# A change to a kernel

A Trainium2 kernel in raw Bass. Each change is traced through the code before it is run; then its result is given, and at the end why.

## The inputs

From the reference program:

~~~python
D_MODEL = 1024
BATCH = 1
SEQ = 256
DEPTH = 2
GRID_W = 64
CTX_LEN = 256
D_MIX = D_MODEL
HEAD_DIM = 64
ATT_W = D_MIX // 2
N_HEADS = ATT_W // HEAD_DIM
N_KV_HEADS = 2
GQA_GROUP = N_HEADS // N_KV_HEADS
KV_W = N_KV_HEADS * HEAD_DIM
CONV_W = D_MIX // 4
FOUR_W = D_MIX - ATT_W - CONV_W
FOUR_HEADS = 4
FOUR_HEAD_DIM = FOUR_W // FOUR_HEADS
CONV_K = 31
WINDOW = 128
BLOCK = 128
ROPE_BASE = 10000.0
EPS = 1e-6
NEG_INF = -1e30
SPLITS = (ATT_W, KV_W, KV_W, ATT_W, CONV_W, CONV_W, CONV_W, FOUR_W, FOUR_W)
IN_W = ATT_W + 2 * KV_W + ATT_W + 3 * CONV_W + 2 * FOUR_W
DEPTH_2 = 1
ROPE_THETA = 10000.0
RMS_EPS = 1e-6
Q_BLOCK = 128
A_HEADS = 8
A_KV_HEADS = 2
IDX_HEADS = 4
IDX_DIM = 64
TOPK_MAX = 256
B_PATTERNS = ((128, 1), (512, 4), (2048, 16))
B_N_GROUPS = 3
B_HEADS = 8
MEM_LEN = 256
M_HEADS = 4
M_HEAD_DIM = 128
BRANCH_WIDTH = 512
N_BRANCHES = 3
MOE_GROUPS = 4
EXPERTS_PER_GROUP = 4
N_EXPERTS = 16
MOE_TOPK = 2
EXPERT_HIDDEN = 512
IN_WIDTH = 6212
def setup_inputs(seed=0):
    out = dict(first_inputs(seed))
    for name, value in second_inputs(seed + 1).items():
        if name != "x":
            out[name + "_2"] = value
    return out
def setup_inputs(seed=0):
    import zlib
    import numpy as np
    out = dict(_drawn_inputs(seed))
    spreads = {}
    factors = {'attn_sink': 8.0,
     'conv_b': 3.333,
     'conv_ln_g': 4.75,
     'conv_ln_b': 3.989,
     'b_four': 4.503,
     'g_mem_2': 8.0,
     'b_gate_2': 2.725,
     'b_group_2': 29.84,
     'b_sub_2': 43.792,
     'g_final_2': 7.774,
     'g_ffn_2': 6.942}
    for name, (base, spread) in spreads.items():
        noise = np.random.default_rng([zlib.crc32(name.encode()), seed]).standard_normal(out[name].shape)
        drawn = base * np.exp(spread * noise) if base else spread * noise
        out[name] = jnp.asarray(drawn.astype(out[name].dtype))
    for name, factor in factors.items():
        out[name] = (out[name] * factor).astype(out[name].dtype)
    return out
~~~

## The kernel

This version passes the check below. Parts that the changes do not touch are left out, as marked.

~~~python
from contextlib import ExitStack
import numpy as np
import concourse.bass as bass
from concourse import mybir
ALU = mybir.AluOpType
ACT = mybir.ActivationFunctionType
AX = mybir.AxisListType
F32 = mybir.dt.float32
P = 128
D = 1024
KT = D // P
SEQ = 256
TT = SEQ // P
DEPTH = 2
HEADS, KVH, HD = 8, 2, 64
# ... lines 16 to 22 left out
CB, CA, KK, VV, QQ, FU, GA, GC, GF = 0, 2, 4, 5, 6, 10, 12, 16, 18
IN1 = 20
AQ, AK, IQ, IK, BQ, BK, AV, BV = 0, 4, 5, 7, 8, 20, 35, 36
# ... lines 26 to 29 left out
AT = {t: t for t in ROPED2} | {MQ[i]: 32 + i for i in range(4)} | {MK + i: (37, 39, 36, 38)[i] for i in range(4)}
ADA = 24
ROPED1 = [KK, QQ, QQ + 1, QQ + 2, QQ + 3]
# ... lines 33 to 38 stand in the diff
LAG = {"l0": 2, "l1": 2, "abm": 2}
HELD = 6
TURNED = 6
ADA_BLOCKS = 4
ADA_CHUNKS = DEPTH * 6 // ADA_BLOCKS
FILLS = ([("gate", 0), ("gate", 1), ("ada", 1), ("gate", 2), ("gate", 3), ("ada", 2), ("gate", 4), ("gate", 5)],
         [("gate", t) for t in range(GATES)])
SEQUENCE = (("gate", 0, 0, 4), ("ada", 1, 0, 2), ("gate", 1, 0, 4), ("ada", 1, 2, 2), ("gate", 2, 0, 4), ("ada", 2, 0, 2),
# ... lines 47 to 50 left out
FILL_STEPS = ([*PIECES[0][:30], None, *PIECES[0][30:]],
              [*PIECES[1][:10], None, None, PIECES[1][10], None, None, None, PIECES[1][11]])
ADA_TURNS = {13: 1, 25: 2}
def fill_of(layer, what, x):
    n = ADA_BLOCKS + len(FILLS[0]) * layer + FILLS[layer].index((what, x))
    if layer:
        return n, n % 2, n - 1
    bank = 1 if what == "ada" or x == GATES - 1 else 0
# ... lines 59 to 66 stand in the diff
BASE = PADDED // UNIT
PAIR_UNITS = 12
PAIRS = N_EXP // 2
# ... lines 70 to 73 left out
CAP = 64
PASSES = SEQ // CAP
TABLE = PAIRS * PASSES
# ... lines 77 to 103 left out
N_C1 = _n
# ... lines 105 to 125 left out
    c0[:, slice(*C0["couple"])] = np.tile(e // 2, TT)
    tok = np.arange(SEQ)
    def rope(c, table, half, pos_of):
        d = i % 32
        freq = f(10000.0) ** (-np.arange(half, dtype=f) / f(half))
        ang = (pos_of[d // half][:, tok].astype(f) * freq[d % half][:, None]).astype(f)
        c[:, slice(*table["cos"])] = np.cos(ang)
        c[:, slice(*table["sin"])] = np.sin(ang) * np.where(i % HD < 32, -1, 1)[:, None]
# ... lines 134 to 156 left out
def build(nc, w_stream, ada_in, x_in, mem_in, cols_in, wfour_in, wsmall_in, c0_in, c1_in, c2_in, slots_in, mv_kept, mem_kept, slots, rows, out):
    ctx = ExitStack()
    with ctx:
        def sb(name, shape):
            return ctx.enter_context(nc.sbuf_tensor(name, shape, F32))
        def sem(name):
            return ctx.enter_context(nc.semaphore(name))
        ring = sb("ring", [P, SLOTS, UNIT, KT * P])
        X = sb("X", [P, 2, KT, SEQ])
        H = sb("H", [P, 2, KT, SEQ])
        PR = sb("PR", [P, 2 * IN1, SEQ])
        UN = sb("UN", [P, 4352])
        Y = sb("Y", [P, 16, SEQ])
        NB = sb("NB", [P, 2048])
        RS, RI, SA = (NB[:, n:n + 512] for n in (0, 512, 1024))
        RT = NB[:, 1536:2048].rearrange("p (b n) -> p b n", b=2)
        MOD = sb("MOD", [P, DEPTH, ADA, 2])
        MODF = MOD.rearrange("p l t s -> p (l t) s")
# ... lines 175 to 179 left out
        SP = sb("SP", [P, 4 * 772 + 4 * 768])
        S1 = SP[:, 0:HELD * 514].rearrange("p (b n) -> p b n", b=HELD)
        PT = SP[:, 4 * 772:].rearrange("p (b n) -> p b n", b=TURNED)
        SQ = sb("SQ", [P, 2, 512])
        c0 = sb("c0", [P, N_C0])
        CW = sb("CW", [P, 4096])
# ... lines 186 to 193 left out
        IW = sb("IW", [P, TT, 8])
# ... lines 195 to 207 left out
        P1 = PR.rearrange("p (t s) n -> p t s n", s=2)
        YB = Y.rearrange("p (t s) n -> p t s n", s=2)
        U = UN[:, 0:1144].rearrange("p (t s n) -> p t s n", t=2, s=2)
        CV = UN[:, 1144:2168].rearrange("p (t s n) -> p t s n", t=2, s=2)
        FT = UN[:, 2168:3192].rearrange("p (t n) -> p t n", t=4)
        VT = UN[:, 3192:3704].rearrange("p (t n) -> p t n", t=4)
# ... lines 214 to 223 left out
        MA = X1[:, 512:1024].rearrange("p (t n) -> p t n", t=TT)
        RL = X1[:, 1024:2048].rearrange("p (h n) -> p h n", h=4)
        IWT = RL[HD:HD + 4, 0, :]
        E1 = PR.rearrange("p t n -> p (t n)")
# ... lines 228 to 231 left out
        YS = E1[:, 4608:5632]
        SEL = E1[:, 5632:5888].rearrange("p (t n) -> p t n", t=TT)
        PX = E1[:, 5888:5888 + TT * EC].rearrange("p (t n) -> p t n", t=TT)
        MK1 = E1[:, 6032:6064].rearrange("p (t n) -> p t n", t=TT)
        CN = E1[:, 6064:6072]
        SW = X1[:, 0:256].rearrange("p (t n) -> p t n", t=TT)
        SWT = X1[:, 256:512]
# ... lines 239 to 244 stand in the diff
                             (UN[:, 4096:4352], (("is_top", 16), ("count", 16), ("first", 16), ("rest", 16), ("second", 16),
                                                 ("both", 16), ("top_1", 4), ("top_2", 4), ("w1", 1), ("w2", 1)))):
            n = 0
# ... lines 248 to 250 left out
        lin = [ctx.enter_context(nc.psum_tensor(f"lin{i}", [P, 512], F32)) for i in range(2)]
        aux = [ctx.enter_context(nc.psum_tensor(f"aux{i}", [P, 512], F32)) for i in range(2)]
        sc = ctx.enter_context(nc.psum_tensor("sc", [P, 2, 1024], F32))
# ... lines 254 to 264 left out
        mem_first, mem_scaled, first_ms, first_root, m_inverse, mod_ready, open_ready, open_taken, mv_stored, mv_in = (
            sem(n) for n in ("mem_first", "mem_scaled", "first_ms", "first_root", "m_inverse", "mod_ready", "open_ready",
                             "open_taken", "mv_stored", "mv_in"))
        unit_in = [sem(f"unit_in{i}") for i in range(SLOTS)]
# ... lines 269 to 282 left out
        x_in_s = [sem("x_in_lo"), sem("x_in_hi")]
        lin_ready, lin_taken = sem("lin_ready"), sem("lin_taken")
        aux_ready, aux_taken = sem("aux_ready"), sem("aux_taken")
        scores_ready, scores_taken = sem("scores_ready"), sem("scores_taken")
        bias_ready, probs_ready, sink_in = (sem(n) for n in ("bias_ready", "probs_ready", "sink_in"))
        fill_ready, fill_taken, gates_act, gated = (sem(n) for n in ("fill_ready", "fill_taken", "gates_act", "gated"))
        probs_scaled, gates_in = sem("probs_scaled"), sem("gates_in")
        silu_c, sinks_ready, pads_ready = sem("silu_c"), sem("sinks_ready"), sem("pads_ready")
        sq_ready, sq_added = sem("sq_ready"), sem("sq_added")
# ... lines 292 to 297 stand in the diff
        normed = {n: sem(f"normed_{n}") for n in NORMS}
        shifted = {n: sem(f"shifted_{n}") for n in ("l0", "l1")}
        four_ready, four_taken = sem("four_ready"), sem("four_taken")
        shifted_x, sc_zeroed = sem("shifted_x"), sem("sc_zeroed")
        route_a, route_b, places_from = sem("route_logits"), sem("route_exp"), sem("places_from")
        ffn_ms, ffn_root, logits_ready, logits_taken = (
            sem(n) for n in ("ffn_ms", "ffn_root", "logits_ready", "logits_taken"))
        rows_cleared, rows_in, rows_stored, gain_ready = (
            sem(n) for n in ("rows_cleared", "rows_in", "rows_stored", "gain_ready"))
# ... lines 307 to 319 left out
        def t0(name):
            return c0[:, slice(*C0[name])]
        def t1(name):
# ... lines 323 to 328 stand in the diff
        def item(q, ks, mask, vs, bank, scale, sink=None, to=None, qs=None):
            return dict(qs=qs or [q], ks=ks, mask=mask, vs=vs, bank=bank, scale=scale, sink=sink, to=to,
                        w=sum(k.shape[-1] for k in ks))
# ... lines 332 to 347 left out
        def branch_a():
            return [item(PR[rows, AT[AQ] + j, t * P:(t + 1) * P], [PR[rows, AT[AK], 0:P * (t + 1)]], MA[:, t, 0:P * (t + 1)],
                         [AVT[:, x, rows] for x in range(t + 1)], (rows, slice(0, P)), HD ** -0.5,
                         to=Y[:, j, t * P:(t + 1) * P])
# ... lines 352 to 384 left out
        turn = {}
        T_LAST = {}
        V_TURN = {}
        block = ctx.enter_context(nc.Block())
        @block.tensor
        def _(pe):
# ... lines 391 to 408 left out
            def frees(m):
                if at["owed"]:
                    at["owed"] -= 1
                    m.then_inc(unit_free, 1)
# ... lines 413 to 418 left out
            def block_of_weights():
# ... lines 420 to 425 left out
                return ring[:, u % SLOTS, b % UNIT, :].rearrange("p (k m) -> p k m", m=P)
            def product(dst, rhs, wait_k=None, order=range(KT)):
                w = block_of_weights()
                for n, k in enumerate(order):
                    if wait_k:
                        wait_k(n)
                    m = mm(dst, w[:, k, :], rhs(k), start=n == 0, stop=n == KT - 1)
# ... lines 433 to 438 stand in the diff
                if i < len(FILL_STEPS[layer]) and FILL_STEPS[layer][i]:
                    what, x, k0 = FILL_STEPS[layer][i]
                    n, b, taken = fill_of(layer, what, x)
                    bank = sc[:, b, 512:1024]
                    if k0 == 0:
                        pe.wait_ge(fill_taken, taken)
                        if n in (ADA_BLOCKS, ADA_BLOCKS + 2):
# ... lines 446 to 479 left out
            def projected_out(key, rhs, n, wait_k, order=range(KT)):
                for t in range(KT):
                    bank = aux_bank((*key, t))
                    product(bank[:, 0:n], rhs, wait_k if t == 0 else None, order).then_inc(aux_ready, 1)
# ... lines 484 to 636 left out
            for layer in range(DEPTH):
                L = f"l{layer}"
                ns = 2 if layer == 0 else 1
                for t in TILES1[4:] if layer == 0 else TILES1:
                    both = layer == 0 or t == KK
                    n = 512 if both else 256
                    rhs = (lambda k: H[:, 0:2, k, :]) if both else (lambda k: H[:, 0, k, :])
                    if t == GF + 1:
# ... lines 645 to 656 stand in the diff
                            (lambda k: pe.wait_ge(shifted[L], KT + k + 1)) if layer == 1 and t == KK else None).then_inc(lin_ready, 1)
                n = ns * SEQ
                pe.wait_ge(lin_taken, turn[L, "tok", 3] + 1)
                for s in range(ns):
                    bank = lin_bank((L, "dft", s))
# ... lines 662 to 680 left out
                bank = lin_bank((L, "var"))
                for t in range(2):
                    m = mm(bank[:, 0:n], t0("ones_c"), SQ[:, t, 0:n], start=t == 0, stop=t == 1)
                m.then_inc(lin_ready, 1)
                pe.wait_ge(roped, 5 * (layer + 1))
                pe.wait_ge(open_taken, 2)
# ... lines 687 to 694 stand in the diff
                if BV <= t < BV + 12:
                    if (t - BV) % 4 == 0:
                        token_tiles(("bv", (t - BV) // 4), [(HB[:, tt], 0, 512) for tt in range(TT)])
                    continue
                bank = lin_bank(("in2", t))
                product(bank[:, 0:SEQ], lambda k: H[:, 0, k, :],
# ... lines 701 to 979 left out
        def _(act):
            fn = nc.scalar.activation
            at = {"lin": 0, "sq": 0, "warm": 0}
            def take():
                n = at["lin"]
                at["lin"] += 1
                act.wait_ge(lin_ready, n + 1)
                return lin[n % 2]
            ropes = [0]
            def half_turned(bank):
                n = ropes[0]
                ropes[0] += 1
                if n >= 2:
                    act.wait_ge(roped, n - 1)
                for q in range(4):
                    r = q ^ 1
                    to = RT[32 * q:32 * q + 32, n % 2, :]
                    if len(bank.shape) == 3:
                        ins = fn(to.rearrange("p (two i) -> p two i", two=TT), bank[32 * r:32 * r + 32, :, :], ACT.Copy)
                    else:
                        ins = fn(to, bank[32 * r:32 * r + 32, 0:SEQ], ACT.Copy)
                return ins
# ... lines 1002 to 1017 left out
            def squares(name, src, ns, ready, between={}):
                squared_all(src, ns, ready, between)
                if KT in between:
                    between[KT]()
                for s in range(ns):
                    fn(RS[:, s * SEQ:(s + 1) * SEQ], take()[:, 0:SEQ], ACT.Sqrt, bias=col("eps")).then_inc(lin_taken, 1)
# ... lines 1024 to 1100 left out
            def memory_again():
                act.dma_start(H[:, 1, :, :].rearrange("p k n -> p (k n)"), mem_kept).then_inc(keys_in, 16)
            def copied_keys(layer):
# ... lines 1104 to 1114 stand in the diff
                        fn(H[:, s, k, :], H[:, s, k, :], ACT.Identity, bias=MOD[:, 1, k, s:s + 1],
                           scale=GS[:, k, s:s + 1]).then_inc(shifted[L], 1)
                if layer == 1:
                    copied_keys(0)
                for t in TILES1:
                    n = 2 if layer == 0 or t == KK else 1
# ... lines 1121 to 1125 left out
                    if t == GF + 1:
                        act.wait_ge(mv_stored, 16)
                        act.wait_ge(mem_stored, 16)
                        for s in range(2):
                            for tt in range(TT):
                                x, bank = s * TT + tt, take()
                                ins = fn(VT[:, x, :], bank[:, 0:P], ACT.Copy)
                                if s < ns:
                                    ins = fn(FT[:, x, :], bank[:, P:384], ACT.Copy)
# ... lines 1135 to 1141 stand in the diff
                            fn(WF[:, l, 1, :, :].rearrange("p f n -> p (f n)"), take()[:, :], ACT.Copy).then_inc(lin_taken, 1)
# ... lines 1143 to 1148 stand in the diff
                    if t in ROPED1:
                        ins = half_turned(bank)
                    ins.then_inc(lin_taken, 1)
                n = ns * SEQ
                for s in range(ns):
                    fn(CS[:, s, :, :].rearrange("p f n -> p (f n)"), take()[:, :], ACT.Copy).then_inc(lin_taken, 1)
                warm_up(ACT.Sqrt)
                fn(RS[:, 0:n], take()[:, 0:n], ACT.Sqrt, bias=col("eps")).then_inc(lin_taken, 1)
# ... lines 1157 to 1282 left out
            for tt in range(TT):
                act.wait_ge(f_inverse, tt + 1)
                act.wait_ge(gained, tt + 1)
                fn(XT[:, tt, 0:512], XG[:, tt, :], ACT.Copy, scale=RV[:, 0, tt:tt + 1]).then_inc(finished_lo, 1)
        @block.gpsimd
        def _(pool):
# ... lines 1289 to 1302 stand in the diff
            pool.wait_ge(tokens_in, 16)
            pool.wait_ge(rows_in, 1)
            for q in range(4):
# ... lines 1306 to 1325 left out
        def _(dve):
# ... lines 1327 to 1334 left out
            def take(key=None):
                n = at["aux"]
                assert key is None or turn[key] == n, (key, turn[key], n)
                at["aux"] += 1
                dve.wait_ge(aux_ready, n + 1)
                return aux[n % 2]
            def add_squares(ks, ns, total=SA):
                for k in ks:
                    if k < 1:
                        continue
                    n = (KT - 1) * at["sq"] + k
                    dve.wait_ge(sq_ready, KT * at["sq"] + k + 1)
                    if k > 1:
                        dve.wait_ge(sq_added, n - 1)
                    c = slice(0, ns * SEQ)
                    v.tensor_tensor(total[:, c], total[:, c] if k > 1 else SQ[:, 0, c], SQ[:, k % 2, c], ALU.add).then_inc(sq_added, 1)
                    if k == KT - 1:
                        at["sq"] += 1
# ... lines 1353 to 1365 left out
            def modulation(chunk):
                bank = take(("mod", chunk)).rearrange("p (c j s) -> p c j s", c=4, j=ADA_BLOCKS)
                tiles = slice(16 * chunk, 16 * (chunk + 1))
                for s in range(2):
                    ins = v.tensor_tensor(MODF[:, tiles, s].rearrange("p (j c) -> p c j", c=4), bank[:, :, :, s],
# ... lines 1371 to 1385 left out
            def gains(layer):
                for s in range(2):
                    v.scalar_tensor_tensor(out=GS[:, :, s], in0=MOD[:, layer, KT:2 * KT, s], scalar=1.0,
                                           in1=col(f"norm_g{layer}", 0, KT), op0=ALU.add, op1=ALU.mult).then_inc(gains_ready, 1)
            ropes = [0]
# ... lines 1391 to 1397 stand in the diff
                    cos, sin = by_parity(cos), by_parity(sin)
                step(v.tensor_tensor(rt, rt, sin, ALU.mult))
                n = step(v.tensor_tensor(y, y, cos, ALU.mult))
                after(n)
                v.tensor_tensor(x, x, RT[0:x.shape[0], b, :], ALU.add).then_inc(roped, 1)
            def attention(name, between=lambda i: None):
                items, lag = STAGES[name], LAG[name]
                n_pairs = len(items) // 2
# ... lines 1406 to 1436 left out
                        v.tensor_copy(it["to"], take()[:, 0:it["to"].shape[-1]]).then_inc(aux_taken, 1)
# ... lines 1438 to 1444 left out
            for layer in range(DEPTH):
                L = f"l{layer}"
                ns = 2 if layer == 0 else 1
                n = ns * SEQ
                if layer == 0:
# ... lines 1450 to 1459 left out
                    for b in range(ADA_BLOCKS):
# ... lines 1461 to 1465 left out
                        dve.wait_ge(normed[L], 4 * (b + 1))
                        for k in (2 * b, 2 * b + 1):
                            v.tensor_scalar(H[:, 0, k, :], H[:, 0, k, :], GS[:, k, 0:1], MOD[:, 0, k, 0:1],
                                            ALU.mult, ALU.add).then_inc(shifted_x, 1)
                        if b == 0:
                            dve.wait_ge(mem_root, 1)
                            inverted = step(v.reciprocal(RT[:, 1, :], RT[:, 0, :]))
                            dve.wait_ge(lin_ready, TT)
# ... lines 1474 to 1479 stand in the diff
                if layer == 0:
                    dve.wait_ge(open_taken, 2)
                else:
                    dve.wait_ge(lin_taken, turn[L, CA + 1] + 1)
# ... lines 1484 to 1488 left out
                def conv(n_taps):
                    for _ in range(min(n_taps, len(taps))):
                        k, t = taps.pop(0)
                        after(last[t])
                        w, u = col(f"conv_w{layer}", t * CONV_K + k), U[:, t, 0:ns, k:k + SEQ]
                        if k == 0:
                            ins = v.tensor_scalar(CV[:, t, 0:ns, :], u, w, col(f"conv_b{layer}", t), ALU.mult, ALU.add)
                        else:
                            ins = v.scalar_tensor_tensor(out=CV[:, t, 0:ns, :], in0=u, scalar=w, in1=CV[:, t, 0:ns, :],
                                                         op0=ALU.mult, op1=ALU.add)
                        if taps:
                            last[t] = step(ins)
                        else:
                            ins.then_inc(conv_done, 1)
# ... lines 1503 to 1511 stand in the diff
                    ins = v.tensor_tensor(CV[:, t, 0:ns, :], CV[:, t, 0:ns, :], bank[:, 0:n].rearrange("p (s n) -> p s n", s=ns), ALU.subtract)
                ins.then_inc(aux_taken, 1)
                dve.wait_ge(aux_taken, at["aux"])
                for t in range(2):
                    ins = v.tensor_tensor(SQ[:, t, 0:n].rearrange("p (s n) -> p s n", s=ns), CV[:, t, 0:ns, :], CV[:, t, 0:ns, :], ALU.mult)
                ins.then_inc(conv_sq, 1)
# ... lines 1518 to 1526 left out
                def conv_normed():
                    dve.wait_ge(lin_taken, turn[L, "var"] + 1)
                    after(step(v.reciprocal(RI[:, 0:n], RS[:, 0:n])))
                    for t in range(2):
                        ins = v.tensor_tensor(CV[:, t, 0:ns, :], CV[:, t, 0:ns, :], RI[:, 0:n].rearrange("p (s n) -> p s n", s=ns), ALU.mult)
                    ins.then_inc(conv_norm, 1)
                def between(p):
                    if p == 2:
                        conv_normed()
                    if layer == 0 and 2 * p - 1 in ADA_TURNS:
                        modulation(ADA_TURNS[2 * p - 1])
# ... lines 1538 to 1543 stand in the diff
                    if k in (4, 5):
                        dve.wait_ge(conv_act, 2 * layer + k - 3)
                    branch = CV[:, k - 4, 0:ns, :] if k in (4, 5) else YB[:, k, 0:ns, :]
                    v.tensor_tensor(YB[:, k, 0:ns, :], branch, P1[:, GA + k, 0:ns, :], ALU.mult).then_inc(gated, 1)
                attention(L, between)
# ... lines 1549 to 1563 stand in the diff
                dve.wait_ge(lin_taken, turn[name] + 1)
                after(step(v.reciprocal(RI[:, c], RS[:, c])))
                for k in range(KT):
                    v.scalar_tensor_tensor(out=dst[:, k, :], in0=X[:, 0, k, :], scalar=gain[:, k:k + 1], in1=RI[:, c],
                                           op0=ALU.mult, op1=ALU.mult).then_inc(normed[name], 1)
            dve.wait_ge(normed["fin1"], KT)
            for t in range(IN2):
# ... lines 1571 to 1576 left out
                    v.tensor_copy(AVT[:, :, :], take(("turn", ("in2", AV)))[:, 0:SEQ].rearrange("p (t n) -> p t n", t=TT)).then_inc(aux_taken, 1)
# ... lines 1578 to 1580 left out
                if t == BQ + 1:
                    rounds = []
                    for tt in range(TT):
# ... lines 1584 to 1586 left out
                        for h in range(4):
                            a = h % 2 * 512 + h // 2 * w
                            ins = v.tensor_scalar(RL[:, h, 0:w], sc[:, s % 2, a:a + w], 0.0, IW[:, tt, h:h + 1], ALU.max, ALU.mult)
# ... lines 1590 to 1686 left out
            link(v.tensor_tensor(RF["both"], RF["first"], RF["second"], ALU.add))
            v.tensor_tensor(by_group(MK1), by_group(RF["both"]), over_group(RF["group"]), ALU.mult).then_inc(places_from, 1)
# ... lines 1689 to 1705 left out
            link(v.tensor_reduce(RF["sum"], RF["e"][:, :, 0:4], AX.X, ALU.add))
            link(v.scalar_tensor_tensor(out=RF["sum"], in0=e2, scalar=1.0, in1=RF["sum"], op0=ALU.add, op1=ALU.mult))
# ... lines 1708 to 1711 left out
            link(v.tensor_tensor(RF["both"], RF["weight1"], RF["weight2"], ALU.add))
            link(v.tensor_tensor(by_group(CM), by_group(RF["both"]), over_group(RF["group"]), ALU.mult))
# ... lines 1714 to 1739 left out
            link(v.scalar_tensor_tensor(out=RW[:, 4, :], in0=RW[:, PASSES - 2, :], scalar=float(PAIRS), in1=t0("couple"),
                                        op0=ALU.mult, op1=ALU.add))
# ... lines 1742 to 1822 left out
def kernel(**inputs):
# ... lines 1824 to 1835 left out
    nothing = np.full(HD - len(iw), a["w_in_2"].shape[2])
# ... lines 1837 to 1851 left out
    ada = [ada_of(a["w_ada"], c) for c in range(1, ADA_CHUNKS)]
# ... lines 1853 to 1877 left out
    for name, key in (("g_mix", "g_mix_2"), ("g_mem", "g_mem_2"), ("g_ffn", "g_ffn_2"), ("b_gate", "b_gate_2")):
# ... lines 1879 to 1902 left out
    for name, x in (("w_stream", w_stream), ("ada_in", ada_in), ("x_in", x_in), ("mem_in", mem_in), ("cols_in", cols), ("wfour_in", wfour),
                    ("wsmall_in", small), ("c0_in", c0), ("c1_in", c1), ("c2_in", c2), ("slots_in", slots)):
        arrays[name] = np.ascontiguousarray(x)
        args.append(nc.dram_tensor(name, x.shape, mybir.dt.int32 if name == "slots_in" else F32, kind="ExternalInput").ap())
# ... lines 1907 to 1915 left out
~~~

## The check

Each version is built for the chip and then run in the instruction-level simulator with its race detector on. The run must end, and the outputs must be finite and agree with the reference within bounds. A version can fail by a data race, a semaphore race, a deadlock, NaN or inf, wrong values, a read of memory that it has not written, or a refusal by the build. The simulator fills memory that was never written with NaN and refuses most reads of bytes that still belong to an earlier tile.

## Change 1, to the kernel above

~~~diff
--- before.py
+++ after.py
@@ -33,6 +33,7 @@
 FIRST1 = [CB, CB + 1, CA, CA + 1, *ROPED1, GF, VV, FU, FU + 1, GF + 1]
 TILES1 = [t for t in FIRST1 if t not in (VV, FU, FU + 1)]
 GATES = IN1 - len(FIRST1)
+FIRST_PAIRED = (4 + FIRST1.index(KK)) // 2
 PER_STEP = (2, 4)
 GATE_STEPS = (1, 4, 7, 10, 13, 16, 40, 42)
 EARLY = len(GATE_STEPS)
@@ -59,8 +60,13 @@
     before = [fill_of(0, *f)[0] for f in FILLS[0][:n - ADA_BLOCKS] if (f[0] == "ada") == bank]
     return n, bank, before[-1] + 1 if before else ADA_BLOCKS - 1 + bank
 NORM_ORDER = (((0, 1),), ((0,), (1,)))
+PAIRED = ((KK, QQ), (QQ + 1, QQ + 2), (QQ + 3, GF))
+QUARTER = 4 * P
+LO_HI = (slice(0, QUARTER), slice(QUARTER, 2 * QUARTER))
+FINAL = (0, 2, 1, 3, 4, 6, 5, 7)
 MIX_ORDER = (6, 7, 4, 5, 0, 1, 2, 3)
 N_HEAD_BLOCKS = DEPTH * (ADA + IN1 + KT) - 4 * ADA_BLOCKS + IN2 + 8 + ADA + 12 + KT
+FIRST_OUT = (4 + len(FIRST1) + sum(n if what == "gate" else 4 * n for what, _, _, n in SEQUENCE if what == "ada") + GATES) // 2
 PADDED = N_HEAD_BLOCKS + N_HEAD_BLOCKS % 2
 UNIT = 2
 SLOTS = 6
@@ -239,6 +245,17 @@
         XT = H[:, 0, :, :].rearrange("p k n -> p (k n)").rearrange("p (t n) -> p t n", t=TT)
         YG = [Y.rearrange("p t n -> p (t n)")[:, q * D:(q + 1) * D] for q in range(4)]
         XG = YG[2].rearrange("p (t n) -> p t n", t=TT)
+        S_IN = [[E1[:, a + QUARTER * q:a + QUARTER * (q + 1)] for q in range(3)] for a in (6144, 7680)]
+        S_IN.append([E1[:, 512 * t:512 * (t + 1)] for t in (VV, FU, FU + 1)])
+        H0 = H[:, 0, :, :].rearrange("p k n -> p (k n)")
+        spare = [E1[:, QUARTER * q:QUARTER * (q + 1)] for q in (0, 1, 2, 3, FU, FU + 1)]
+        spare += [H0[:, QUARTER * q:QUARTER * (q + 1)] for q in range(4)]
+        spare += [CW[:, N_C1 + QUARTER * q:N_C1 + QUARTER * (q + 1)] for q in range(2)]
+        S_OUT = [spare[3 * n:3 * n + 3] for n in range(4)]
+        T_IN = Y.rearrange("p t n -> p (t n)").rearrange("p (q k n) -> p q k n", q=4, k=4)
+        T_IN = [T_IN[:, q, :, :] for q in range(4)]
+        T_OUT = SP[:, 4 * 772:].rearrange("p (q k n) -> p q k n", q=3, k=4)
+        T_OUT = [FT, *(T_OUT[:, q, :, :] for q in range(3))]
         RF = {}
         for whole, tiles in ((RO, (("logits", 20), ("place", 16), ("weight1", 16), ("weight2", 16), ("d", 5), ("e", 5), ("gap", 4),
                                    ("group", 4), ("is_top_g", 4), ("count_g", 4), ("top_g", 1), ("sum", 1))),
@@ -292,6 +309,9 @@
         dve_step = sem("dve_step")
         roped, conv_done, conv_sq, conv_norm, conv_act, four_even, four_odd = (
             sem(n) for n in ("roped", "conv_done", "conv_sq", "conv_norm", "conv_act", "four_even", "four_odd"))
+        weights_mixed, tokens_mixed = sem("weights_mixed"), sem("tokens_mixed")
+        in_part, in_read, in_added, half_in = (sem(n) for n in ("in_part", "in_read", "in_added", "half_in"))
+        out_part, out_read = sem("out_part"), sem("out_read")
         idx_mask, merged, gains_ready = sem("idx_mask"), sem("merged"), sem("gains_ready")
         NORMS = ["l0", "l1", "fin1", "mix"]
         ffn_in, ffn_scale, tk_ready, tk_in = (sem(n) for n in ("ffn_in", "ffn_scale", "tk_ready", "tk_in"))
@@ -323,6 +343,15 @@
             return cb[:, slice(*C1[name])]
         def t2(name):
             return cb[:, slice(*C2[name])]
+        def in_banks(n):
+            return sc[:, n % 2, 0:SEQ], aux[n % 2][:, 0:SEQ], sc[:, (n + 1) % 2, 512:512 + SEQ]
+        def out_banks(p):
+            return lin[p % 2][:, 0:SEQ], sc[:, p % 2, 0:SEQ], sc[:, p % 2, 512:512 + SEQ]
+        def out_at(p, product):
+            x = p % 2
+            return 14 * (p // 2) + {1: 2 * x + 1, 5: 2 * x + 2, 2: 5 + x, 6: 7 + x, 7: 9 + x, 3: 11 + x, 4: 13 + x}[product]
+        def out_final(t):
+            return out_at(t // 2, 4 if t % 2 else 3)
         def GT(t, b):
             n = 3 * t + b
             return H[:, 1, 2 + n, :] if n < 6 else Y[:, 6 + n, :] if n < EARLY else PR[:, n, :]
@@ -433,6 +462,83 @@
                     if n < KT - 1:
                         frees(m)
                 return m
+            def unit_of_pair():
+                u = at["block"] // UNIT
+                at["block"] += UNIT
+                at["owed"], at["open"] = at["owed"] + at["open"], 0
+                pe.wait_ge(unit_in[u % SLOTS], 16 * (u // SLOTS + 1))
+                return ring[:, u % SLOTS, :, :]
+            def quarter(dst, left, right, start=True):
+                for i in range(4):
+                    m = mm(dst, left[:, i * P:(i + 1) * P], right[:, i, :], start=start and i == 0, stop=i == 3, skip_group_check=True)
+                    if i < 3:
+                        frees(m)
+                return m
+            def paired_in(n):
+                w, (s1, s2, s4) = unit_of_pair(), S_IN[n]
+                lo, hi = LO_HI
+                t1, t3, t2, t4 = T_IN
+                alpha, beta, gamma = in_banks(n)
+                if n < 2:
+                    pe.wait_ge(open_taken, n + 1)
+                    pe.wait_ge(aux_taken, at["aux"])
+                    pe.wait_ge(fill_taken, ADA_BLOCKS)
+                else:
+                    pe.wait_ge(in_read, 5 * (n - 1))
+                    pe.wait_ge(in_added, 3 * (n - 1))
+                quarter(alpha, w[:, 0, lo], H[:, 0, 0:4, :]).then_inc(in_part, 1)
+                quarter(beta, w[:, 0, hi], H[:, 0, 4:8, :]).then_inc(in_part, 1)
+                pe.wait_ge(in_read, 5 * n + 1)
+                pe.wait_ge(weights_mixed, 4 * n + 3)
+                pe.wait_ge(tokens_mixed, 3)
+                quarter(alpha, s2, t2, start=False).then_inc(in_part, 1)
+                quarter(gamma, s1, t1).then_inc(in_part, 1)
+                pe.wait_ge(in_read, 5 * n + 2)
+                quarter(alpha, w[:, 1, lo], t3, start=False).then_inc(in_part, 1)
+                pe.wait_ge(in_read, 5 * n + 3)
+                pe.wait_ge(weights_mixed, 4 * n + 4)
+                quarter(gamma, s4, H[:, 1, 4:8, :], start=False).then_inc(in_part, 1)
+                pe.wait_ge(in_read, 5 * n + 4)
+                pe.wait_ge(tokens_mixed, 4)
+                quarter(alpha, w[:, 1, hi], t4, start=False).then_inc(in_part, 1)
+                at["owed"] += 1
+            def paired_out(first_p):
+                couple = (first_p, first_p + 1)
+                hi, lo = LO_HI
+                t1, t3, t2, t4 = T_OUT
+                w = {}
+                for p in couple:
+                    w[p] = unit_of_pair()
+                    alpha, _, gamma = out_banks(p)
+                    if p >= 2:
+                        pe.wait_ge(out_read, out_at(p - 2, 4))
+                    else:
+                        pe.wait_ge(gated, 4)
+                        pe.wait_ge(fill_taken, ADA_BLOCKS + len(FILLS[0]))
+                    quarter(alpha, w[p][:, 0, lo], YB[:, 4:8, 0, :]).then_inc(out_part, 1)
+                    pe.wait_ge(tokens_mixed, 5)
+                    pe.wait_ge(weights_mixed, 4 * (len(PAIRED) + p) + 1)
+                    quarter(gamma, S_OUT[p][0], t1).then_inc(out_part, 1)
+                pe.wait_ge(gated, KT)
+                for p in couple:
+                    quarter(out_banks(p)[1], w[p][:, 0, hi], YB[:, 0:4, 0, :]).then_inc(out_part, 1)
+                for p in couple:
+                    pe.wait_ge(out_read, out_at(p, 1))
+                    pe.wait_ge(weights_mixed, 4 * (len(PAIRED) + p) + 3)
+                    pe.wait_ge(tokens_mixed, 7)
+                    quarter(out_banks(p)[0], S_OUT[p][1], t2, start=False).then_inc(out_part, 1)
+                for p in couple:
+                    pe.wait_ge(out_read, out_at(p, 6))
+                    quarter(out_banks(p)[0], w[p][:, 1, lo], t3, start=False).then_inc(out_part, 1)
+                for p in couple:
+                    pe.wait_ge(out_read, out_at(p, 5))
+                    pe.wait_ge(weights_mixed, 4 * (len(PAIRED) + p) + 4)
+                    quarter(out_banks(p)[2], S_OUT[p][2], YB[:, 0:4, 1, :], start=False).then_inc(out_part, 1)
+                for p in couple:
+                    pe.wait_ge(out_read, out_at(p, 7))
+                    pe.wait_ge(tokens_mixed, 8)
+                    quarter(out_banks(p)[0], w[p][:, 1, hi], t4, start=False).then_inc(out_part, 1)
+                at["owed"] += 2
             filling = {}
             def fill(layer, i):
                 ns = 2 - layer
@@ -645,12 +751,16 @@
                         token_tiles((L, "tok"), [(H[:, s], tt, 384 if s < ns else P) for s in range(2) for tt in range(TT)],
                                     lambda: (lin_bank((L, GF + 1)), n, rhs))
                         continue
-                    if layer == 0 and t == QQ:
+                    if layer == 0 and t == GF:
                         pe.wait_ge(consts_in, 3 * 16)
                         for l in range(DEPTH):
-                            pe.wait_ge(fill_taken, ADA_BLOCKS - 1 + l)
+                            pe.wait_ge(in_added, 3 * (len(PAIRED) - 1 + l))
                             mm(sc[:, l, 512:1024], t1("bc"), wfour[:, l, :, :], start=True, stop=True).then_inc(four_ready, 1)
                             mm(lin_bank(("four", l))[:, :], t1("bs"), wfour[:, l, :, :], start=True, stop=True).then_inc(lin_ready, 1)
+                    if layer == 0 and t in sum(PAIRED, ()):
+                        if t in (p[0] for p in PAIRED):
+                            paired_in([p[0] for p in PAIRED].index(t))
+                        continue
                     bank = lin_bank((L, t))
                     product(bank[:, 0:n], rhs,
                             (lambda k: shifted_both(k, 1)) if t == 0 else
@@ -687,8 +797,12 @@
                 if layer:
                     pe.wait_ge(keys_taken, 2)
                 attention(L, lambda i: fill(layer, i))
-                projected_out((L, "out"), lambda k: YB[:, k, 0:ns, :], n, lambda n: pe.wait_ge(gated, KT * layer + n + 1),
-                              MIX_ORDER)
+                if layer == 0:
+                    paired_out(0)
+                    paired_out(2)
+                else:
+                    projected_out((L, "out"), lambda k: YB[:, k, 0:ns, :], n, lambda n: pe.wait_ge(gated, KT * layer + n + 1),
+                                  MIX_ORDER)
                 memory_keys(layer, lambda: mean_squares(*(("mix", "fin1") if layer else ("norm0", "norm1"))))
             HB = H[:, 0].rearrange("p k (i two) -> p two k i", two=TT)
             for t in range(IN2):
@@ -1104,11 +1218,31 @@
                 for x in range(2):
                     act.wait_ge(keys_ready, 2 * layer + x + 1)
                     fn(PR[:, AT[MK + 2 * layer + x], :], sc[:, x, 0:SEQ], ACT.Copy).then_inc(keys_taken, 1)
+            def paired_in(n):
+                t, u = PAIRED[n]
+                alpha, _, gamma = in_banks(n)
+                act.wait_ge(in_part, 7 * n + 1)
+                fn(P1[:, t, 0, :], alpha, ACT.Copy).then_inc(in_read, 1)
+                act.wait_ge(in_part, 7 * n + 3)
+                fn(P1[:, t, 1, :], alpha, ACT.Copy).then_inc(in_read, 1)
+                act.wait_ge(in_part, 7 * n + 4)
+                if n >= 2:
+                    act.wait_ge(in_added, 3 * (n - 2) + 2)
+                fn(SA[:, n % 2 * SEQ:(n % 2 + 1) * SEQ], gamma, ACT.Copy).then_inc(in_read, 1)
+                act.wait_ge(in_part, 7 * n + 5)
+                fn(P1[:, u, 1, :], alpha, ACT.Copy).then_inc(in_read, 1)
+                act.wait_ge(in_part, 7 * n + 7)
+                fn(P1[:, u, 0, :], alpha, ACT.Copy).then_inc(in_read, 1)
+                act.wait_ge(in_added, 3 * n + 1)
+                half_turned(P1[:, t, 0, :]).then_inc(half_in, 1)
+                if u in ROPED1:
+                    act.wait_ge(in_read, 5 * n + 5)
+                    half_turned(P1[:, u, 0, :]).then_inc(half_in, 1)
             for layer in range(DEPTH):
                 L = f"l{layer}"
                 ns = 2 if layer == 0 else 1
                 if layer == 1:
-                    squares(L, lambda k: X[:, 0:2, k, :], 2, lambda k: act.wait_ge(aux_taken, turn["l0", "out", k] + 1))
+                    squares(L, lambda k: X[:, 0:2, FINAL[k], :], 2, lambda k: act.wait_ge(out_read, out_final(FINAL[k])))
                     act.wait_ge(gains_ready, 2)
                     for i, (k, s) in enumerate((k, s) for streams in NORM_ORDER[1] for k in range(KT) for s in streams):
                         act.wait_ge(normed[L], i + 1)
@@ -1135,7 +1269,7 @@
                                 ins.then_inc(lin_taken, 1)
                         if layer == 1:
                             memory_again()
-                    if layer == 0 and t == QQ:
+                    if layer == 0 and t == GF:
                         for l in range(DEPTH):
                             act.wait_ge(four_ready, l + 1)
                             fn(WF[:, l, 0, :, :].rearrange("p f n -> p (f n)"), sc[:, l, 512:1024], ACT.Copy).then_inc(four_taken, 1)
@@ -1143,6 +1277,10 @@
                     if layer == 0 and t in (CA, CA + 1):
                         act.wait_ge(open_ready, t - CA + 1)
                         fn(P1[:, t, 0:2, :], sc[:, t - CA, 0:512], ACT.Copy).then_inc(open_taken, 1)
+                        continue
+                    if layer == 0 and t in sum(PAIRED, ()):
+                        if t in (p[0] for p in PAIRED):
+                            paired_in([p[0] for p in PAIRED].index(t))
                         continue
                     bank = take()[:, 0:n * SEQ]
                     ins = fn(P1[:, t, 0:n, :], bank, ACT.Sigmoid if t < CA else ACT.Copy)
@@ -1289,14 +1427,30 @@
             nc.gpsimd.memset(SC[:, :, :], 0.0).then_inc(sc_zeroed, 1)
             nc.gpsimd.memset(U[:, :, :, 0:PAD], 0.0)
             nc.gpsimd.memset(U[:, :, :, PAD + SEQ:], 0.0).then_inc(pads_ready, 1)
+            def mixed(n, u, lo, hi, to):
+                w = ring[:, u % SLOTS, :, :]
+                pool.wait_ge(unit_in[u % SLOTS], 16 * (u // SLOTS + 1))
+                nc.gpsimd.tensor_tensor(to[0], w[:, 1, lo], w[:, 1, hi], ALU.add).then_inc(weights_mixed, 1)
+                pool.wait_ge(weights_mixed, 4 * n + 1)
+                nc.gpsimd.tensor_tensor(w[:, 1, lo], w[:, 0, lo], w[:, 1, lo], ALU.subtract).then_inc(weights_mixed, 1)
+                nc.gpsimd.tensor_tensor(to[1], to[0], w[:, 0, lo], ALU.subtract).then_inc(weights_mixed, 1)
+                pool.wait_ge(weights_mixed, 4 * n + 3)
+                nc.gpsimd.tensor_tensor(to[2], w[:, 0, hi], to[1], ALU.subtract).then_inc(weights_mixed, 1)
+            for n in range(len(PAIRED)):
+                pool.wait_ge(fill_ready, 3 if n == 0 else 4)
+                mixed(n, FIRST_PAIRED + n, *LO_HI, S_IN[n])
             pool.wait_ge(sinks_ready, 1)
-            n = 0
             for name in ("l0", "l1"):
                 for i, it in enumerate(STAGES[name]):
                     g = first[name] + i
                     if g >= HELD:
                         pool.wait_ge(probs_ready, g - HELD + 1)
                     nc.gpsimd.tensor_copy(S_of(g)[1][:, 0:1], SK[:, it["sink"]:it["sink"] + 1]).then_inc(sink_in, 1)
+                if name == "l0":
+                    for n in range(4):
+                        if n == 2:
+                            pool.wait_ge(fill_ready, ADA_BLOCKS + len(FILLS[0]))
+                        mixed(len(PAIRED) + n, FIRST_OUT + n, *LO_HI[::-1], S_OUT[n])
             nc.gpsimd.memset(MARK[:, 1:2], 0.0).then_inc(marked, 1)
             pool.wait_ge(marked, 1)
             pool.wait_ge(table_cleared, 16)
@@ -1391,7 +1545,10 @@
             def rope(key, x, cos, sin, halves=False):
                 b = ropes[0] % 2
                 ropes[0] += 1
-                dve.wait_ge(lin_taken, turn[key] + 1)
+                if key is None:
+                    dve.wait_ge(half_in, ropes[0])
+                else:
+                    dve.wait_ge(lin_taken, turn[key] + 1)
                 rt, y = RT[0:x.shape[0], b, :], x
                 if halves:
                     rt, y = (z.rearrange("p (two i) -> p two i", two=TT) for z in (rt, x))
@@ -1474,6 +1631,17 @@
                             after(inverted)
                             for k in range(KT):
                                 v.tensor_tensor(MG[:, k, :], MG[:, k, :], RT[:, 1, :], ALU.mult).then_inc(mem_normed, 1)
+                        if b == 2:
+                            dve.wait_ge(shifted["l0"], 4)
+                            dve.wait_ge(shifted_x, 4)
+                            v.tensor_tensor(T_IN[0], H[:, 1, 0:4, :], H[:, 0, 0:4, :], ALU.subtract).then_inc(tokens_mixed, 1)
+                    dve.wait_ge(shifted["l0"], KT)
+                    dve.wait_ge(shifted_x, KT)
+                    dve.wait_ge(tokens_mixed, 1)
+                    v.tensor_tensor(T_IN[1], H[:, 1, 4:8, :], H[:, 1, 0:4, :], ALU.subtract).then_inc(tokens_mixed, 1)
+                    v.tensor_tensor(T_IN[2], H[:, 1, 4:8, :], T_IN[0], ALU.subtract).then_inc(tokens_mixed, 1)
+                    dve.wait_ge(tokens_mixed, 3)
+                    v.tensor_tensor(T_IN[3], H[:, 0, 4:8, :], T_IN[2], ALU.subtract).then_inc(tokens_mixed, 1)
                 else:
                     gains(1)
                     norm_both(1)
@@ -1503,9 +1671,27 @@
                 if layer == 0:
                     dve.wait_ge(consts_in, 3 * 16)
                     dve.wait_ge(mem_stored, 16)
-                for t in ROPED1:
-                    conv(9)
-                    rope((L, t), P1[:, t, 0, :], t1("cos"), t1("sin"))
+                if layer == 0:
+                    for q, (t, u) in enumerate(PAIRED):
+                        _, beta, gamma = in_banks(q)
+                        conv(4)
+                        if q:
+                            for done in PAIRED[q - 1]:
+                                rope(None, P1[:, done, 0, :], t1("cos"), t1("sin"))
+                        dve.wait_ge(in_part, 7 * q + 2)
+                        dve.wait_ge(in_read, 5 * q + 1)
+                        v.tensor_tensor(P1[:, t, 0, :], P1[:, t, 0, :], beta, ALU.add).then_inc(in_added, 1)
+                        conv(8)
+                        dve.wait_ge(in_read, 5 * q + 4)
+                        v.tensor_tensor(P1[:, u, 1, :], P1[:, u, 1, :], SA[:, q % 2 * SEQ:(q % 2 + 1) * SEQ], ALU.add).then_inc(in_added, 1)
+                        dve.wait_ge(in_part, 7 * q + 6)
+                        v.tensor_tensor(P1[:, t, 1, :], P1[:, t, 1, :], gamma, ALU.add).then_inc(in_added, 1)
+                    conv(4)
+                    rope(None, P1[:, PAIRED[-1][0], 0, :], t1("cos"), t1("sin"))
+                else:
+                    for t in ROPED1:
+                        conv(9)
+                        rope((L, t), P1[:, t, 0, :], t1("cos"), t1("sin"))
                 conv(len(taps))
                 bank = take((L, "mean"))
                 for t in range(2):
@@ -1538,6 +1724,9 @@
                     n_pairs = len(STAGES[L]) // 2
                     for n_gate in range(2 * (p - n_pairs - 1), 2 * (p - n_pairs)) if n_pairs < p < n_pairs + 3 else ():
                         gate_by(n_gate)
+                    if layer == 0 and p == n_pairs + 2:
+                        dve.wait_ge(gated, 4)
+                        v.tensor_tensor(T_OUT[0], YB[:, 4:8, 1, :], YB[:, 4:8, 0, :], ALU.subtract).then_inc(tokens_mixed, 1)
                 def gate_by(n_gate):
                     k = MIX_ORDER[n_gate]
                     dve.wait_ge(gates_act, KT * layer + n_gate + 1)
@@ -1549,15 +1738,46 @@
                 dve.wait_ge(aux_taken, at["aux"])
                 for n_gate in range(4, KT):
                     gate_by(n_gate)
-                for t in range(KT):
-                    bank = take((L, "out", t))
-                    for s in range(ns):
-                        ins = v.scalar_tensor_tensor(out=X[:, s, t, :], in0=bank[:, s * SEQ:(s + 1) * SEQ],
-                                                     scalar=MOD[:, layer, 2 * KT + t, s:s + 1], in1=X[:, s, t, :],
-                                                     op0=ALU.mult, op1=ALU.add)
-                    ins.then_inc(aux_taken, 1)
-                    add_squares([t - 1], 2)
-                add_squares([KT - 1], 2)
+                if layer == 0:
+                    dve.wait_ge(gated, KT)
+                    dve.wait_ge(tokens_mixed, 5)
+                    v.tensor_tensor(T_OUT[2], YB[:, 0:4, 1, :], T_OUT[0], ALU.subtract).then_inc(tokens_mixed, 1)
+                    v.tensor_tensor(T_OUT[1], YB[:, 0:4, 1, :], YB[:, 4:8, 1, :], ALU.subtract).then_inc(tokens_mixed, 1)
+                    dve.wait_ge(tokens_mixed, 6)
+                    v.tensor_tensor(T_OUT[3], YB[:, 0:4, 0, :], T_OUT[2], ALU.subtract).then_inc(tokens_mixed, 1)
+                    def joined(p, product, bank, s, t, before=None):
+                        dve.wait_ge(out_part, out_at(p, product))
+                        if before:
+                            dve.wait_ge(out_read, out_at(p, before))
+                        v.scalar_tensor_tensor(out=X[:, s, t, :], in0=out_banks(p)[bank], scalar=MOD[:, 0, 2 * KT + t, s:s + 1],
+                                               in1=X[:, s, t, :], op0=ALU.mult, op1=ALU.add).then_inc(out_read, 1)
+                    for c in (0, 2):
+                        for p in (c, c + 1):
+                            joined(p, 1, 0, 0, 2 * p)
+                            joined(p, 5, 2, 1, 2 * p + 1)
+                        for p in (c, c + 1):
+                            joined(p, 2, 1, 0, 2 * p, before=1)
+                        if c:
+                            add_squares([0, 1], 2)
+                        for p in (c, c + 1):
+                            joined(p, 6, 0, 1, 2 * p)
+                        if c:
+                            add_squares([2, 3], 2)
+                        for p in (c, c + 1):
+                            joined(p, 7, 0, 1, 2 * p + 1, before=5)
+                        for p in (c, c + 1):
+                            joined(p, 3, 2, 1, 2 * p, before=6)
+                        for p in (c, c + 1):
+                            joined(p, 4, 0, 0, 2 * p + 1)
+                    add_squares(range(4, KT), 2)
+                    dve.wait_ge(out_read, out_at(3, 4))
+                else:
+                    for t in range(KT):
+                        bank = take((L, "out", t))
+                        v.scalar_tensor_tensor(out=X[:, 0, t, :], in0=bank[:, 0:SEQ], scalar=MOD[:, layer, 2 * KT + t, 0:1],
+                                               in1=X[:, 0, t, :], op0=ALU.mult, op1=ALU.add).then_inc(aux_taken, 1)
+                        add_squares([t - 1], 2)
+                    add_squares([KT - 1], 2)
             dve.wait_ge(aux_taken, at["aux"])
             for name, c, dst, gain in (("mix", slice(0, SEQ), H[:, 0], GG[:, 2, :]),
                                        ("fin1", slice(SEQ, 512), X[:, 0], col("final_g", 0, KT))):
~~~

### Trace

1. Hunks in order.
- Constants: `FIRST_PAIRED` = (4+4)//2 = 4, `PAIRED`, `QUARTER` = 512, `FINAL`, `FIRST_OUT`.
- Aliases: `S_IN` (E1, that is PR), `S_OUT` (E1, H0, CW), `T_IN` (Y), `T_OUT` (FT, and SP from 3088).
- Eight new semaphores; `in_banks`, `out_banks`, `out_at`.
- PE: `unit_of_pair`, `quarter`, `paired_in`, `paired_out`; the "four" matmuls move from QQ to GF.
- ACT: `paired_in`, a new `squares` wait, "four" copies moved.
- Pool: `mixed` writes `S_IN`, `S_OUT` and the ring in place.
- DVE: `rope` on `half_in`, `T_IN`, adds, `T_OUT`, `joined`.

2. Algebra. With a11, a12 = `w[:,0,lo/hi]`, a21, a22 = `w[:,1,lo/hi]`, and b11, b21 = H stream 0, b12, b22 = stream 1: s1 = a21+a22, s3 = a11−a21, s2 = s1−a11, s4 = a12−s2; t1 = b12−b11, `T_IN[1]` = b22−b12, t2 = b22−t1, `T_IN[3]` = b21−t2. Alpha runs P1, P1+P6, +P7, then +a22(b21−t2). Expanding the last: P1+P6+P7 = a21·b11 + a22(b22−b12+b11), and adding a22(b21−b22+b12−b11) leaves a21·b11 + a22·b21, which is C21 for `P1[:, u, 0, :]`. C12 = alpha(P1+P6) + gamma(P5 + s4·b22) and C22 = P1+P6+P7 + `SA` (P5) match too. `paired_out` swaps lo and hi, as does `LO_HI[::-1]`.

3. Weight blocks and `FIRST_OUT`. The layer-0 stream after 4 opening blocks follows FIRST1, so KK is block 8, unit 4; the pairs are units 4, 5, 6, slots 4, 5, 0. `FIRST_OUT` = (4+13+4·Σn+7)//2. The total `N_HEAD_BLOCKS` streams 48−16 = 32 ada blocks; the printed part of SEQUENCE shows 2+2+2 pieces. The rest of SEQUENCE is left out, so the value is not settled here.

4. Counts. `in_part` 7, `in_read` 5, `in_added` 3, `weights_mixed` 4 per pair, as the waits assume. PE order in `paired_out(0)` is 1,5,1,5,2,2,6,6,7,7,3,3,4,4, giving for p=0 positions 1,2,5,7,9,11,13, equal to `out_at`. DVE `joined` runs the same order. `half_in` totals 2+2+1 = 5, the DVE ropes 2+2+1 = 5, and `roped` 5 meets `pe.wait_ge(roped, 5)`.

5. Deadlock in ropes? ACT in pair 1 turns rope 2 after `roped` ≥ 1; DVE ropes pair 0 at the start of q=1, needing only `half_in` 2. ACT waits `in_added` 4, which DVE gives after `in_part` 9 and `in_read` 6. PE pair 1 needs no DVE count beyond `aux_taken`. The chain unwinds.

6. PSUM banks, input. n=0: alpha sc[0] low bank, beta aux0, gamma sc[1] high bank; n=1: sc[1] low, aux1, sc[0] high; n=2 as n=0, behind `in_read` 5 and `in_added` 3. Alpha is rewritten only after `in_read` 5n+1, +2, +4. Gamma is read by ACT before `in_read` 5n+3, and by DVE after `in_part` 7q+6. Each bank holds one group, so the Trainium skill's warning in "PSUM — Partial Sum Buffer" about a second `first_mm` clearing bits is not met. "four" l=0 writes sc[0] high after `in_added` 6, l=1 writes sc[1] high after 9; both are the last gamma reads.

7. The moved "four" block on PE. It is placed after the `t == GF + 1` branch and fires at GF, after `paired_in(2)`; ACT does likewise, so the `lin` turns stay aligned.

8. Same-engine hazards. Pool op 2 overwrites `w[:,1,lo]` after waiting 4n+1; op 4 waits 4n+3. DVE `T_IN[2]` waits `tokens_mixed` 1 and `T_IN[3]` waits 3. `rope` in q=1 touches `P1[:, KK, 0, :]`, added in q=0; `half_in` follows `in_added` 1 through ACT. `SA` halves: ACT rewrites half 0 at n=2 after `in_added` 2, the DVE read. Closed.

9. Pool against PE in the ring. PE reads `w[:,0,*]` while Pool writes only `w[:,1,lo]`; PE reads that after `weights_mixed` 4n+3. Release: `at["owed"] += 1` is paid on a later matmul, after PE waited 4n+4. In `paired_out` both units are owed only at the end. No early refill.

10. `S_IN` addresses. 6144–7680 is P1 tiles 12–14, 7680–9216 tiles 15–17 (GA, GC gates), whose gate values ACT writes in attention, after `roped` 5. `S_IN[2]` is tiles 5, 10, 11 (VV, FU), never projected. Whether the opening phase aliases these (MG and others) is in lines left out; `fill_ready` 3 and 4 are the gates.

11. `S_OUT[0]` and `[1]`: P1 tiles 0–3 and 10–11. Tiles 0–3 were read by DVE for the GLU before `conv`. Pool arrives after its sink loop, which waited `probs_ready`, itself behind `roped` 5 from DVE. Tiles 10–11 were read by PE in pair 2, earlier than the attention matmuls. Ordered.

12. `S_OUT[2]`, `[3]` overwrite H0, the rhs of the gate fills. Pool waits `fill_ready` 4+8 = 12, the last fill; the Trainium skill, "TensorE: Matmul & The Clock Gate", states matmuls finish in program order. `CW[:, N_C1:N_C1+1024]` needs N_C1 ≤ 3072 and an unused tail; those lines are left out.

13. Ring capacity for Pool. `mixed` for `FIRST_OUT` blocks Pool until that unit lands, after all l0 sink copies, so attention does not depend on it. Units 0 and 1 need only earlier units freed by fills. Units 2, 3 lie within 6 slots. The l1 sink copies follow later. No cycle.

14. `T_OUT`. `T_OUT[0]` = FT, last read by the dft matmuls, long before. `T_OUT[1..3]` overlay PT, read by PE in attention; DVE writes after `dve.wait_ge(aux_taken, at["aux"])` and all attention takes. `T_IN` in Y is last read by pair 2 before YB is written. YB tiles 4–7 are the first four of `MIX_ORDER`, so `gated` 4 covers them.

15. Output banks. p=0 writes lin0, sc[0] low, sc[0] high after `gated` 4 and `fill_taken` 12. p=1 has the same waits. sc low banks are written after `gated` 8, past attention. lin0/lin1 were last used for "var", read by ACT before attention. p=2 waits `out_read` 13, covering all p=0 reads; p=3 waits 14. `memory_keys` then writes sc low banks and `mean_squares` the lin banks; their waits are left out, though the squares follow `out_final` 28 only for the last tile.

16. `squares` order. `out_final` for FINAL gives 11, 12, 13, 14, 25, 26, 27, 28. Tile 0 ends at product 3 (11), tile 1 at product 4 (13), with product 7 at 9. X read-modify chains carry `before`. `add_squares([0,1])` in c=2 needs only counts 11, 12, already given.

17. Weighing. No printed line yields a certain fault. The riskiest accesses are Pool's writes to H0, closed by `pool.wait_ge(fill_ready, ADA_BLOCKS + len(FILLS[0]))`, and the bank reuse after `paired_out(2)`, whose waits are unprinted. A race in an unseen alias remains the main alternative; the forecast is a pass.

Verdict before the run: it passes the check (chance of passing: 57 in 100).

### Result

The version passed the check. It also gave the right result on a Trainium2 chip.

## Why change 1 passed

A near version failed with a data race:

~~~text
PsumBankConflict: PSUM bank conflict (core 0): DVE READ(aux0) and the earlier PE WRITE(aux0) both use PSUM bank 2, partitions 0-31, and nothing orders them: the earlier instruction is PE instruction #116 and engine DVE is only synchronized with PE instructions through #108.
Prior Instruction I-264 :  PE Matmult out=[dt.float32@aux0_set+256:[[512, 128], [1, 256]]] in=[dt.float32@Y_set+768:[[4096, 128], [1, 256]], dt.float32@PR_set+6528:[[10240, 128], [1, 128]]] start_tensor_calc=False stop_tensor_calc=True tile_size=(128, 128) tile_position=(0, 0)  update:S[in_part]++1
[cut]
~~~

From that version to this one:

~~~diff
--- before.py
+++ after.py
@@ -345,5 +345,5 @@
             return cb[:, slice(*C2[name])]
         def in_banks(n):
-            return sc[:, n % 2, 0:SEQ], aux[n % 2][:, 0:SEQ], aux[n % 2][:, SEQ:2 * SEQ]
+            return sc[:, n % 2, 0:SEQ], aux[n % 2][:, 0:SEQ], sc[:, (n + 1) % 2, 512:512 + SEQ]
         def out_banks(p):
             return lin[p % 2][:, 0:SEQ], sc[:, p % 2, 0:SEQ], sc[:, p % 2, 512:512 + SEQ]
@@ -483,4 +483,5 @@
                     pe.wait_ge(open_taken, n + 1)
                     pe.wait_ge(aux_taken, at["aux"])
+                    pe.wait_ge(fill_taken, ADA_BLOCKS)
                 else:
                     pe.wait_ge(in_read, 5 * (n - 1))
@@ -751,8 +752,8 @@
                                     lambda: (lin_bank((L, GF + 1)), n, rhs))
                         continue
-                    if layer == 0 and t == QQ:
+                    if layer == 0 and t == GF:
                         pe.wait_ge(consts_in, 3 * 16)
                         for l in range(DEPTH):
-                            pe.wait_ge(fill_taken, ADA_BLOCKS - 1 + l)
+                            pe.wait_ge(in_added, 3 * (len(PAIRED) - 1 + l))
                             mm(sc[:, l, 512:1024], t1("bc"), wfour[:, l, :, :], start=True, stop=True).then_inc(four_ready, 1)
                             mm(lin_bank(("four", l))[:, :], t1("bs"), wfour[:, l, :, :], start=True, stop=True).then_inc(lin_ready, 1)
@@ -1269,5 +1270,5 @@
                         if layer == 1:
                             memory_again()
-                    if layer == 0 and t == QQ:
+                    if layer == 0 and t == GF:
                         for l in range(DEPTH):
                             act.wait_ge(four_ready, l + 1)
~~~

The weak point is PSUM bank sharing in `paired_in`. DVE reads `beta` after `in_part` 7q+2 and `in_read` 5q+1, while PE goes on to `quarter(gamma, s1, t1)` with no wait on that read.

The rule comes from the Trainium skill, "PSUM — Partial Sum Buffer": two engines collide on one bank and quadrant even at disjoint columns. The message applies the same rule.

The near version put `gamma` at `aux[n % 2][:, SEQ:2 * SEQ]`, in `beta`'s bank. I-264 writes `aux0_set+256` from `Y_set+768` (`T_IN[0]`, i=3) and `PR_set+6528` (6144+384, `S_IN[0][0]`), so it is the last matmul of `quarter(gamma, s1, t1)` in pair 0. The DVE read is likely the `beta` add: #108 would be `in_part` 2, and two quarters of four matmuls reach #116. That version on a chip: not run.

The line that holds is `sc[:, (n + 1) % 2, 512:512 + SEQ]`, which gives `gamma` its own bank. After pair 0, `aux0` is next rewritten by pair 2, behind `in_added` 3. The other users of the upper `sc` banks are ordered too: `pe.wait_ge(fill_taken, ADA_BLOCKS)` comes before the first `gamma` write, and the moved `four_ready` matmuls wait for `in_added` 6 and 9, the last `gamma` read of each bank.

The trace in hindsight. Step 6 decided it, placing alpha, beta and gamma in separate banks; it omitted the `fill_taken` wait.

False steps:
- Step 3, "(4+13+4·Σn+7)//2": `FIRST1` has 14 entries and `GATES` is 6; the sum stays 20.
- Step 5, "needs no DVE count beyond `aux_taken`": pair 1 also waits `tokens_mixed` 3 and 4, already met in pair 0.
- Step 15, "lin0/lin1 were last used for "var"": "var" takes one bank only, and attention's transposes use both banks after it.

Steps 3, 10, 12, 13 and 15 rested on left-out lines. The run found no fault from `FIRST_OUT`, the aliases, the `CW` tail or the bank reuse after `paired_out(2)`, and the chip result was right.

To carry over. When a change splits a product into partial sums read out while PE keeps writing, map each partial sum to its 2 KiB PSUM bank and check that every ACT or DVE read is ordered against every PE write to that bank, not only to the same columns. After moving a sum to another bank, check that bank's earlier and later users.
